# A change to a kernel

A Trainium2 kernel in raw Bass. Each change is traced through the code before it is run; then its result is given, and at the end why.

## The inputs

From the reference program:

~~~python
D_MODEL = 2048
BATCH = 1
SEQ = 256
DEPTH = 2
A_WIDTH = D_MODEL // 2
B_WIDTH = D_MODEL - A_WIDTH
A_GROUPS = 8
A_GROUP_DIM = A_WIDTH // A_GROUPS
CHUNK = 128
CONV_WIDTH = 3
ATTN_HEAD_DIM = 128
ATTN_HEADS = D_MODEL // ATTN_HEAD_DIM
DILATED_BRANCHES = ((128, 1), (512, 4), (2048, 16))
ATTN_BLOCK = 128
ROPE_THETA = 10000.0
FFN_DIM = 4 * D_MODEL
N_EVEN = (DEPTH + 1) // 2
N_ODD = DEPTH // 2
RMS_EPS = 1e-6
LN_EPS = 1e-5
ROPE_DIM = 64
Q_BLOCK = 128
NORM_EPS = 1e-6
NEG_INF = -1e30
DA_HEADS = 4
DA_QK_DIM = 64
DA_V_DIM = 128
DA_WIDTH = DA_HEADS * DA_V_DIM
DA_SUBLN_EPS = 1e-5
SW_HEADS = 16
SW_KV_HEADS = 2
SW_HEAD_DIM = 64
SW_WINDOW = 128
SW_WIDTH = SW_HEADS * SW_HEAD_DIM
SW_KV_WIDTH = SW_KV_HEADS * SW_HEAD_DIM
MLA_HEADS = 4
MLA_NOPE_DIM = 128
MLA_ROPE_DIM = 64
MLA_V_DIM = 128
MLA_Q_RANK = 512
MLA_KV_RANK = 512
MLA_WIDTH = MLA_HEADS * MLA_V_DIM
D_MIX = DA_WIDTH + SW_WIDTH + MLA_WIDTH
D_IN = 5952
_drawn_inputs = setup_inputs
def setup_inputs(seed=0):
    out = dict(first_inputs(seed))
    for name, value in second_inputs(seed + 1).items():
        if name != "x":
            out[name + "_2"] = value
    return out
def setup_inputs(seed=0):
    import zlib
    import numpy as np
    out = dict(_drawn_inputs(seed))
    spreads = {}
    factors = {'pre_norm_w_2': 3.189,
     'post_norm_w_2': 4.845,
     'diff_lambda_q1_2': 3.382,
     'diff_lambda_k1_2': 3.653,
     'diff_lambda_q2_2': 8.0,
     'diff_lambda_k2_2': 4.761,
     'diff_subln_w_2': 8.0,
     'sink_logits_2': 7.836,
     'mla_q_norm_w_2': 8.0,
     'mla_kv_norm_w_2': 8.0}
    for name, (base, spread) in spreads.items():
        noise = np.random.default_rng([zlib.crc32(name.encode()), seed]).standard_normal(out[name].shape)
        drawn = base * np.exp(spread * noise) if base else spread * noise
        out[name] = jnp.asarray(drawn.astype(out[name].dtype))
    for name, factor in factors.items():
        out[name] = (out[name] * factor).astype(out[name].dtype)
    return out
~~~

## The kernel

This version passes the check below. Parts that the changes do not touch are left out, as marked.

~~~python
import math
import numpy as np
import concourse.bass as bass
from concourse import mybir
from contextlib import ExitStack
F32 = mybir.dt.float32
F32R = mybir.dt.float32r
I32 = mybir.dt.int32
ACT = mybir.ActivationFunctionType
ALU = mybir.AluOpType
AXIS_X = mybir.AxisListType.X
P = 128
TOKENS = 256
TB = TOKENS // P
D = 2048
KB = D // P
UNITS = 16
LAYERS = 2
A_BLOCKS = 8
WIDE = 4 * P
KT_WIDE = UNITS // 4
HALF_CHUNKS = [(0, 2), (2, 4)]
WARM = 11
# ... lines 24 to 29 stand in the diff
N_QKV = 3 * HEADS
N_DA = 4 * DA_HEADS
N_KV = 4
N_SW = 2 * SW_BLOCKS
N_LATENT = 8
N_MLA = 2 * MLA_HEADS
N_LAYER2 = N_DA + N_KV + N_SW + N_LATENT + N_MLA + N_OUT
# ... lines 37 to 42 left out
C_LAYER2 = C_MLP1 + N_MLP
# ... lines 44 to 52 left out
LOADED = CHUNKS + AHEAD
# ... lines 54 to 58 left out
LATENT = 4
COLS = 3 * P
NORMS = 6
G_PRE = 0
# ... lines 63 to 73 left out
def build(nc, stream, x_t, x_rows, columns, gains_post, lambdas, w_spatial, b_spatial, positions, tables, out):
    ctx = ExitStack()
    with ctx:
        def sb(name, shape, dt=F32):
            return ctx.enter_context(nc.sbuf_tensor(name, shape, dt))
        sems = {}
        def sem(name):
            if name not in sems:
                sems[name] = ctx.enter_context(nc.semaphore(name))
# ... lines 83 to 90 stand in the diff
        with nc.sbuf_tensor("x_squares", [P, KB, TOKENS], F32) as x_squares, \
                nc.sbuf_tensor("x_in", [P, KB, TOKENS], F32) as x_in:
            pass
        inner = sb("inner", [P, KB, 2, TOKENS], F32R)
# ... lines 95 to 106 left out
        ident = consts[:, 0:P]
# ... lines 108 to 113 left out
        rope2 = sb("rope2", [P, 2, TOKENS])
        rope_s = sb("rope_s", [P, 2, TOKENS])
        y = sb("y", [P, 2, TOKENS])
        scaled = sb("scaled", [P, 2, TOKENS])
# ... lines 118 to 122 left out
        scale_pre = sb("scale_pre", [P, TOKENS])
        scale_lat = sb("scale_lat", [P, 2, TOKENS])
        swapped = sb("swapped", [P, TOKENS])
        turned = sb("turned", [P, TOKENS])
        q_t = sb("q_t", [P, TOKENS])
        k_t = sb("k_t", [P, TOKENS])
        v_t = sb("v_t", [P, TOKENS])
        v_four = sb("v_four", [P, TB, WIDE])
# ... lines 131 to 136 stand in the diff
        gate = sb("gate", [P, TOKENS])
        diff_gates = [gate[:, :], rope_q[:, 0, :]]
        tanh_g = sb("tanh_g", [P, TOKENS])
        prob = sb("prob", [P, 2, COLS])
        prob_t = sb("prob_t", [P, 2, COLS])
# ... lines 142 to 148 stand in the diff
            return small[:, 2 * bank:2 * bank + 2] if t is None else small[:, 2 * bank + t:2 * bank + t + 1]
        def denom(bank, t=None):
            return small[:, 4 + 2 * bank:6 + 2 * bank] if t is None else small[:, 4 + 2 * bank + t:5 + 2 * bank + t]
        def inverse(bank, t=None):
# ... lines 153 to 155 left out
        mean_of, root_of = small[:, 16:18], small[:, 18:20]
        av_moments, av_var, av_root = small[:, 20:24], small[:, 24:26], small[:, 26:28]
        post_sums = sums[:, 0:TB * GROUPS].rearrange("p (n g) -> p n g", n=TB)
        pre_sums = sums[:, 8:8 + TB * GROUPS].rearrange("p (n g) -> p n g", n=TB)
        post_part, post_mean, post_root = sums[:, 16:18], sums[:, 18:20], sums[:, 20:22]
# ... lines 161 to 166 stand in the diff
        score = [psum_bank(f"score{i}") for i in range(2)]
        head_out = psum_bank("head_out")
        extra = psum_bank("extra")
# ... lines 170 to 172 left out
        high_ready, low_ready = sem("high_ready"), sem("low_ready")
        product_done, summed = sem("product_done"), sem("summed")
# ... lines 175 to 178 left out
        def at(value):
            return max(value, 0)
        def rows(n):
            return slice(n * P, (n + 1) * P)
# ... lines 183 to 190 left out
        def _(sp):
            def load(c):
                sp.dma_start(raw[:, c % 4, :], stream[c]).then_inc(landed[c % 4], 16)
# ... lines 194 to 197 left out
            def load_input(i):
                blocks = slice(KT_WIDE * i, KT_WIDE * (i + 1))
                sp.dma_start(x_in[:, blocks, :], x_t[:, blocks, :]).then_inc(sem(f"x_landed_{i}"), 16)
# ... lines 201 to 232 left out
        def _(pe):
# ... lines 234 to 240 left out
            def product(c, s, x, units=UNITS, hooks=None, bank=None, freed=None, order=None, flip=False, first=True,
                        last=True):
                order = order or list(range(units))
                first_of[0] = None if flip or not first else order[0]
                def high_pass():
                    pe.wait_ge(high_ready, c + 1)
                    for kt in order:
                        if hooks and kt in hooks:
                            hooks[kt]()
                        mm = high_unit(s, kt, x, bank, flip and kt == order[-1])
                    return mm
                def low_pass():
                    pe.wait_ge(low_ready, c + 1)
                    for kt in order:
                        mm = low_unit(s, kt, x, not flip and last and kt == order[-1], flip and kt == order[0], bank)
                    return mm
                pe.wait_ge(summed, at(c - 3) if freed is None else freed)
                if flip:
                    low_pass()
                    mm = high_pass()
                else:
                    high_pass()
                    mm = low_pass()
                mm.then_inc(product_done, 1)
# ... lines 265 to 279 left out
            def wide_low(c, i, s, x, bank, units=range(KT_WIDE), low=None):
                pe.wait_ge(*(low or (low_ready, c + 1)))
                for a in units:
                    kt = KT_WIDE * i + a
                    for n in range(TB):
                        mm = nc.tensor.matmul(acc[bank + n][:, :], x[:, kt, 0, n * P:(n + 1) * P],
                                              w_low[:, s, a * WIDE:(a + 1) * WIDE], start=False, stop=(kt == KB - 1),
                                              skip_group_check=True)
# ... lines 288 to 372 left out
            def input_group(c, n, banks, out0):
# ... lines 374 to 386 left out
                one_half(c, 0, 1, xs, banks, ready=first(1), hooks={fourth: lambda: turn_rows(m, 3)}, low_last=False)\
                    .then_inc(product_done, 1)
                one_half(c + 1, 1, 1, xs, banks, ready=first(1), low_last=False,
                         hooks={4: lambda: turn_rows(m, 4), 8: lambda: turn_rows(m, 5)}).then_inc(product_done, 1)
# ... lines 391 to 398 left out
            def spread(r):
                pe.wait_ge(sem("root_ready"), r + 1)
                for n in range(TB):
                    mm = nc.tensor.transpose(extra[:, n * P:(n + 1) * P], root_of[:, n:n + 1].to_broadcast([P, P]), ident)
                mm.then_inc(sem("spread_done"), 1)
            def scores(u, bank, pairs, q_ready):
                q_ready()
                pe.wait_ge(sem("prob_t_ready"), at(u - 1))
# ... lines 407 to 410 left out
                mm.then_inc(sem("scores_done"), 1)
            def turn_prob(u, bank, count=1):
                pe.wait_ge(sem("prob_ready"), u + count)
# ... lines 414 to 426 stand in the diff
                    pe.wait_ge(sem("v_four_ready"), TB * four + TB)
                pe.wait_ge(sem(free), at(o))
# ... lines 429 to 434 left out
            def mlp_section(c0, split0, n, r, m, off, out0):
                def turn_up():
                    for half in range(TB):
                        pe.wait_ge(sem("up_squared"), TB * (m // 2) + half + 1)
# ... lines 439 to 465 left out
            for _ in range(WARM):
                nc.tensor.matmul(extra[:, 0:TOKENS], kr_pair[:, 0, 0:P], kr_pair[:, 1, :], start=True, stop=True,
                                 skip_group_check=True)
# ... lines 469 to 511 left out
            def dilated_scores(hd):
                def ready():
                    pe.wait_ge(sem("rotated"), 2 * hd + 2)
# ... lines 515 to 517 left out
            for i in range(HEADS // 4):
# ... lines 519 to 523 left out
                else:
                    pe.wait_ge(summed, c - 2)
# ... lines 526 to 547 left out
            out_section(C_OUT1, 2, 80, ((2, 3), (0, 1)), C_OUT1 - 2, 5 * FINAL_GROUPS, hooks={
                0: {2: lambda: dilated_weigh(hd - 1), 6: lambda: dilated_scores(hd)},
# ... lines 550 to 556 stand in the diff
                        pe.wait_ge(sem("rotated"), rot0 + 2 * hd + 2)
                    for j in range(2):
                        a = j * (P // 2)
                        scores(u0 + 2 * hd + j, j, [(q_t[a:a + P // 2, :], k_t[a:a + P // 2, :])], ready)
# ... lines 561 to 567 stand in the diff
                        pe.wait_ge(sem("scale_ready"), 5 + 3 * l)
                    for n in range(TB):
                        mm = nc.tensor.transpose(extra[:, rows(n)], head_rows[:, rows(n)], ident)
# ... lines 571 to 573 left out
                def diff_weigh(hd):
                    values = v_four[:, :, hd * P:(hd + 1) * P]
                    pe.wait_ge(sem("prob_t_ready"), u0 + 2 * hd + 2)
                    pe.wait_ge(sem("v_four_ready"), TB * (HEADS // 4 + 2 * l + 1))
                    pe.wait_ge(sem("out_read"), o0 + hd)
# ... lines 579 to 585 left out
                for hd in range(DA_HEADS):
                    for j in range(3):
# ... lines 588 to 599 left out
                            diff_scores(hd)
                        if j == 2 and hd > 0:
# ... lines 602 to 614 stand in the diff
                def window_weigh(b):
                    for j in range(2):
                        a = j * (P // 2)
                        weigh(u0 + 8 + 2 * b + j, j, vw_nat, source0 + DA_HEADS + b, part=(a, a + P // 2),
                              free="source_ready")
                def window(i, first):
                    for g in range(2):
                        b, c = 2 * i + g, c0 + N_DA + N_KV + 4 * i + 2 * g
                        lone = first and g == 0
                        product(c, 2 * g, xs)
                        product(c + 1, 2 * g + 1, xs, hooks={13: lambda: diff_out(DA_HEADS - 1)} if lone
                                else {14: lambda: window_turns(b - 1)})
# ... lines 627 to 633 stand in the diff
                window(0, True)
                for i in range(1, SW_BLOCKS // 2):
                    window(i, False)
                def latent_stat(k):
# ... lines 638 to 646 stand in the diff
                    if i == LATENT:
                        latent_stat(0)
                def latent_products(c, s, where, base, freed, hook=None):
                    pe.wait_ge(high_ready, c + 1)
                    pe.wait_ge(*freed)
                    pe.wait_ge(sem("latent_ready"), 2 * LATENT * (l + 1))
                    for m in range(len(where)):
                        for kt in range(LATENT):
                            w = w_high[:, s, (LATENT * m + kt) * P:(LATENT * m + kt + 1) * P]
                            for part in range(2):
                                nc.tensor.matmul(where[m], w, latent[:, base[m] + kt, part, :],
                                                 start=(m % 2 == 0 and kt == 0 and part == 0), stop=False,
                                                 skip_group_check=True)
                    if hook:
                        hook()
                    pe.wait_ge(low_ready, c + 1)
# ... lines 663 to 667 left out
                    mm.then_inc(product_done, 1)
                def halves(*banks):
                    return [acc[b][:, a:a + TOKENS] for b in banks for a in (0, TOKENS)]
                def latent_values(c, s, banks, hook):
                    pe.wait_ge(high_ready, c + 1)
# ... lines 673 to 677 left out
                    pe.wait_ge(low_ready, c + 1)
# ... lines 679 to 681 left out
                    mm.then_inc(product_done, 1)
# ... lines 683 to 685 left out
                            pe.wait_ge(sem("rotated"), rot0 + 19 + hd // 2)
# ... lines 687 to 714 left out
        def _(act):
# ... lines 716 to 719 left out
            def ahead(c, s, units=UNITS):
                high(c + AHEAD, (s + AHEAD) % 4, units)
# ... lines 722 to 725 left out
            def passage(m, c, last_sum, gain_read):
                def turn(k):
# ... lines 728 to 731 left out
                    for b in range(KT_WIDE):
                        kt = KT_WIDE * j + b
                        nc.scalar.activation(xs[:, kt, 0, rows(n)], turn_banks[k % 3][:, b * P:(b + 1) * P], ACT.Copy,
                                             scale=column(G_PRE + KB * (m + 1) + kt)).then_inc(sem("xs_high"), 1)
# ... lines 736 to 792 left out
                act.wait_ge(sem("source_ready"), src + 1)
# ... lines 794 to 832 left out
            def swap(rot, c, s, half, to=swapped, free=None):
                act.wait_ge(summed, c + 1)
                act.wait_ge(sem("rot_sin"), at(rot) if free is None else free)
                exchange(y[:, s % 2, :], half, to)
            def exchange(src, half, to=swapped):
                for a in range(0, P, half):
                    b = a + half if (a // half) % 2 == 0 else a - half
                    cp = nc.scalar.activation(to[a:a + half, :], src[b:b + half, :], ACT.Copy)
                cp.then_inc(sem("swapped_ready"), 1)
# ... lines 842 to 849 left out
            def copy_prob(u, bank, count=1):
# ... lines 851 to 860 stand in the diff
            def input_high(a, b):
                for kt in range(a, b):
                    nc.scalar.activation(xs[:, kt, 0, :], x_in[:, kt, :], ACT.Copy, scale=column(G_PRE + kt))\
                        .then_inc(sem("xs_high"), 1)
            def half_high(c, p):
                a, b = HALF_CHUNKS[p]
                act.wait_ge(landed[c] if p else sem(f"half_landed_{c}"), 16)
                nc.scalar.activation(w_high[:, c, a * WIDE:b * WIDE], raw[:, c, a * WIDE:b * WIDE], ACT.Copy)\
                    .then_inc(high_ready if p else sem("half_high"), 1)
# ... lines 870 to 885 left out
            def gelu_av(g):
                act.wait_ge(product_done, 4 * g + 4)
                act.wait_ge(sem("root_ready"), 1)
                for n in range(TB):
                    nc.scalar.activation(a_v[:, n, g * WIDE:(g + 1) * WIDE], acc[2 * g + n][:, :], ACT.Gelu_apprx_tanh,
                                         scale=root_of[:, n:n + 1]).then_inc(sem("av_copied"), 1)
# ... lines 892 to 902 left out
                        act.wait_ge(sem("source_ready"), at(2 * j))
# ... lines 904 to 925 left out
            def copy_four(i, banks, r, done, free):
                act.wait_ge(product_done, done)
                act.wait_ge(sem("root_ready"), r + 1)
                act.wait_ge(sem("head_done"), free)
# ... lines 930 to 962 left out
            head_high(hd)
# ... lines 964 to 970 stand in the diff
                    nc.scalar.activation(tanh_g[:, :], scaled[:, 1, :], ACT.Tanh, scale=0.5)\
# ... lines 972 to 980 left out
                ahead(c0 + 2, 2)
                ahead(c0 + 3, 3)
                copy_four(HEADS // 4 + 2 * l, (0, 1), 4 + 7 * l, c0 + 4, done0)
                for hd in range(DA_HEADS):
# ... lines 985 to 1012 stand in the diff
                        copy_prob(u0 + 8 + 2 * b + j, j)
                def window(i, first):
                    for g in range(2):
                        b, c = 2 * i + g, c0 + N_DA + N_KV + 4 * i + 2 * g
# ... lines 1017 to 1023 stand in the diff
                            window_copies(b - 1)
                        ahead(c + 1, 2 * g + 1)
                        gate_tanh(DA_HEADS + b)
                        if lone:
# ... lines 1028 to 1036 left out
                for i in range(N_LATENT):
# ... lines 1038 to 1041 left out
                    nc.scalar.activation(latent[:, i, 0, :], scaled[:, i % 2, :], ACT.Copy,
                                         scale=latent_gain(l, i)).then_inc(sem("latent_high"), 1)
                    if i % LATENT > 1:
                        act.wait_ge(sem("latent_added"), (2 * l + i // LATENT) * (LATENT - 1) + i % LATENT - 1)
                    elif i or l:
                        act.wait_ge(sem("latent_added"), (2 * l + i // LATENT) * (LATENT - 1))
                    nc.scalar.activation(latent_sq[:, i % 2, :], scaled[:, i % 2, :], ACT.Square)\
# ... lines 1049 to 1054 stand in the diff
                for pair in range(2):
                    act.wait_ge(product_done, c + 2)
                    act.wait_ge(sem("rot_sin"), rot0 + 18 + pair)
# ... lines 1058 to 1086 left out
        def _(pool):
            def root(r, used, count):
                pool.wait_ge(sem("mean_ready"), r + 1)
                pool.wait_ge(sem(used), count)
                nc.gpsimd.tensor_tensor(root_of, mean_of, minus_half[:, :], ALU.pow).then_inc(sem("root_ready"), 1)
# ... lines 1092 to 1134 left out
        def _(dve):
# ... lines 1136 to 1140 left out
            def ahead(c, s, units=UNITS):
                low(c + AHEAD, (s + AHEAD) % 4, units)
            def sum_halves(c, s, bank=None, count=1):
                dve.wait_ge(product_done, c + 1)
                V.tensor_reduce(y[:, s % 2, :],
                                acc[s if bank is None else bank][:, :].rearrange("p (a t) -> p t a", a=2),
                                AXIS_X, ALU.add)\
                    .then_inc(summed, count)
            def scale_by(to, c, s, scale, done):
                dve.wait_ge(summed, c + 1)
                V.tensor_tensor(to, y[:, s % 2, :], scale, ALU.mult).then_inc(sem(done), 1)
            def mean(r, count, eps, stat_sem, value):
                dve.wait_ge(sem(stat_sem), value)
                dve.wait_ge(sem("root_ready"), at(r))
# ... lines 1155 to 1242 left out
                dve.wait_ge(sem("root_ready"), r)
# ... lines 1244 to 1283 left out
                dve.wait_ge(sem("root_ready"), r + 1)
                for n in range(TB):
                    V.tensor_scalar(v_four[:, n, :], acc[2 - off + n][:, :], root_of[:, n:n + 1], 0.0, ALU.mult, ALU.max)\
                        .then_inc(*((summed, KT_WIDE) if n else (sem("source_ready"), KT_WIDE)))
# ... lines 1288 to 1300 left out
                            .then_inc(sem("source_ready"), 1)
# ... lines 1302 to 1349 left out
            def rotate_cos(c, s, table):
                dve.wait_ge(summed, c + 1)
                V.tensor_tensor(scaled[:, 0, :], y[:, s % 2, :], table[:, 0, :], ALU.mult).then_inc(sem("rot_cos"), 1)
            def rotate(rot, cos, table, to, free):
                dve.wait_ge(sem("swapped_ready"), rot + 1)
                V.tensor_tensor(turned[:, :], swapped[:, :], table[:, 1, :], ALU.mult).then_inc(sem("rot_sin"), 1)
                dve.wait_ge(sem("rot_sin"), rot + 1)
                dve.wait_ge(sem("rot_cos"), cos + 1)
                free()
                V.tensor_tensor(to[:, :], scaled[:, 0, :], turned[:, :], ALU.add).then_inc(sem("rotated"), 1)
            def mask_max(u, bank, mask, scale, neg_sink=None):
                dve.wait_ge(sem("scores_done"), u + 1)
# ... lines 1362 to 1467 left out
                V.tensor_tensor(source[:, 0, :], scaled[:, 0, :], q_t[:, :], ALU.mult).then_inc(sem("source_ready"), 1)
# ... lines 1469 to 1479 left out
                V.tensor_tensor(source[:, 1, :], k_t[:, :], turned[:, :], ALU.mult).then_inc(sem("source_ready"), 1)
# ... lines 1481 to 1549 left out
            for i in range(HEADS // 4):
# ... lines 1551 to 1562 left out
                for g in range(4):
                    hd, cq, s = 4 * i + g, c + 4 + 2 * g, 2 * g % 4
                    def free():
                        dve.wait_ge(sem("scores_done"), hd)
# ... lines 1567 to 1597 left out
            link(V.tensor_scalar(rope2[:, 1, :], rope2[:, 1, :], column(SIGN), None, ALU.mult))
            dve.wait_ge(sem("sinks_ready"), 1)
            dve.wait_ge(sem("gains_ready"), 1)
# ... lines 1601 to 1607 stand in the diff
                def gate_in(c, s, g):
                    if g:
                        dve.wait_ge(sem("tanh_ready"), gate0 + g)
                    scale_by(scaled[:, 1, :], c, s, scale_pre[:, :], "gate_scaled")
                def gate_out(g, to=gate[:, :], used=0):
                    dve.wait_ge(sem("tanh_ready"), gate0 + g + 1)
                    dve.wait_ge(sem("source_ready"), 144 + gate0 + g - used)
                    V.scalar_tensor_tensor(out=to, in0=tanh_g[:, :], scalar=1.0, in1=scaled[:, 1, :],
                                           op0=ALU.add, op1=ALU.mult).then_inc(sem("gate_ready"), 1)
                def diff_finish(hd):
                    dve.wait_ge(sem("head_turned"), DA_HEADS * l + hd + 1)
                    dve.wait_ge(sem("gate_ready"), gate0 + hd + 1)
                    V.scalar_tensor_tensor(out=source[:, 0, :], in0=extra[:, 0:TOKENS], scalar=subln_gain[:, l:l + 1],
                                           in1=diff_gates[hd % 2], op0=ALU.mult, op1=ALU.mult)\
                        .then_inc(sem("source_ready"), 1)
                def finish(g, done, gate_of=gate[:, :]):
# ... lines 1624 to 1626 left out
                    V.scalar_tensor_tensor(out=source[:, 0, :], in0=head_out[:, 0:TOKENS], scalar=0.5, in1=gate_of,
                                           op0=ALU.mult, op1=ALU.mult).then_inc(sem("source_ready"), 1)
                def combine(hd):
                    u = u0 + 2 * hd
                    dve.wait_ge(sem("exp_ready"), 2 * u + 4)
                    V.reciprocal(small[:, 8:12], small[:, 4:8]).then_inc(sem("inverse_ready"), 2)
                    dve.wait_ge(sem("inverse_ready"), u + 2)
                    V.tensor_scalar(inverse(1), inverse(1), lam[:, l:l + 1], None, ALU.mult).then_inc(sem("lam_inverse"), 1)
                    dve.wait_ge(sem("lam_inverse"), DA_HEADS * l + hd + 1)
# ... lines 1636 to 1638 left out
                    dve.wait_ge(sem("second_scaled"), DA_HEADS * l + hd + 1)
# ... lines 1640 to 1643 left out
                def diff_mean(hd):
                    dve.wait_ge(sem("head_squared"), DA_HEADS * l + hd + 1)
                    dve.wait_ge(sem("root_ready"), r0 + 1 + hd)
                    V.tensor_scalar(mean_of, head_sums, 1.0 / P, SUBLN_EPS, ALU.mult, ALU.add)\
                        .then_inc(sem("mean_ready"), 1)
                def diff_scale(hd):
                    dve.wait_ge(sem("root_ready"), r0 + 2 + hd)
# ... lines 1651 to 1659 left out
                for hd in range(DA_HEADS):
                    c, s, p = c0 + 4 + 3 * hd, 3 * hd % 4, 3 * hd
                    def free():
                        dve.wait_ge(sem("scores_done"), u0 + 2 * hd)
# ... lines 1664 to 1669 stand in the diff
                        diff_gate_out(hd - 1)
                        combine(hd - 1)
# ... lines 1672 to 1677 left out
                    rotate_cos(c + 1, s + 1, rope_s)
                    if hd > 1:
                        diff_finish(hd - 2)
# ... lines 1681 to 1693 stand in the diff
                sum_halves(c, 0)
                rotate_cos(c, 0, rope_s)
                diff_mean(hd - 1)
                diff_gate_out(hd)
# ... lines 1698 to 1732 stand in the diff
                        gate_in(c + 1, 1, DA_HEADS + b)
                        if lone:
                            diff_finish(DA_HEADS - 1)
# ... lines 1736 to 1742 left out
                        for j in range(2):
                            normalise(u0 + 8 + 2 * b + j, j, sink=16 * l + 2 * b + j)
                        split_low(split0 + DA_HEADS + b - 1, DA_HEADS + b - 1, 0)
# ... lines 1746 to 1751 stand in the diff
                    if i > 1:
                        dve.wait_ge(sem("latent_squared"), N_LATENT * l + i - 1)
# ... lines 1754 to 1761 left out
                    V.scalar_tensor_tensor(out=latent[:, i, 1, :], in0=scaled[:, i % 2, :], scalar=latent_gain(l, i),
                                           in1=latent[:, i, 0, :], op0=ALU.mult, op1=ALU.subtract)\
# ... lines 1764 to 1769 stand in the diff
                        scale_out(5 + 3 * l, scale_lat[:, 0, :])
                        scaled_tables(rope2, rope_q, scale_lat[:, 0, :], "rope_q_scaled", l + 1)
# ... lines 1772 to 1777 left out
                def mla_gate_out(hd):
                    gate_out(12 + hd, mla_gates[hd % 2], int(hd > 0))
                def mla_ropes():
                    dve.wait_ge(sem("scores_done"), u0 + 24)
                    for pair in range(2):
                        dve.wait_ge(sem("swapped_ready"), rot0 + 19 + pair)
                        if pair:
                            dve.wait_ge(sem("rotated"), rot0 + 19)
                        V.tensor_tensor(turned[:, :], swapped[:, :], rope_q[:, 1, :], ALU.mult).then_inc(sem("rot_sin"), 1)
                        V.tensor_tensor(scaled[:, 0, :], acc[1][:, pair * TOKENS:(pair + 1) * TOKENS], rope_q[:, 0, :],
                                        ALU.mult).then_inc(summed if pair else sem("qr_cos"), 1)
                        dve.wait_ge(*((summed, c + 2) if pair else (sem("qr_cos"), l + 1)))
                        dve.wait_ge(sem("rot_sin"), rot0 + 19 + pair)
                        V.tensor_tensor(mla_qr[pair], scaled[:, 0, :], turned[:, :], ALU.add).then_inc(sem("rotated"), 1)
                def mla_nopes(k, first, banks):
                    dve.wait_ge(product_done, c + k + 1)
                    dve.wait_ge(sem("scores_done"), u0 + 24 + first)
# ... lines 1795 to 1803 left out
                    split_low(split0 + 12 + hd, 12 + hd, 0)
                c = c + N_LATENT
# ... lines 1806 to 1813 stand in the diff
                mla_nopes(2, 0, (2, 3))
# ... lines 1815 to 1845 left out
def weight_stream(w_in_ab, w_out_ab, w_qkv, w_o, w_up, w_down, w_in_2, w_uq_2, w_ukv_2, w_out_2):
    stream = np.zeros((LOADED, P, UNITS, P), np.float32)
    at = [0]
    def put(columns):
        stream[at[0]] = columns.reshape(UNITS, P, P).transpose(1, 0, 2)
        at[0] += 1
    def blocks(w, first, count=1, width=P):
        for i in range(count):
            put(w[:, first + width * i:first + width * (i + 1)])
    def wide(w, first):
        for i in range(4):
            rows = w[i * WIDE:(i + 1) * WIDE, first:first + WIDE].reshape(KT_WIDE, P, WIDE)
# ... lines 1858 to 1861 left out
    for first in range(width, 2 * width, WIDE):
# ... lines 1863 to 1881 left out
        for hd in range(4 * i, 4 * i + 4):
# ... lines 1883 to 1887 left out
    half = P // 2
    for layer in range(LAYERS):
        w = w_in_2[layer]
        wide(w, 1024)
        for hd in range(DA_HEADS):
# ... lines 1893 to 1902 stand in the diff
                                    w[:, first + half * (8 + b):first + half * (9 + b)]], 1))
        blocks(w, 4352, LATENT)
        blocks(w, 4864, LATENT)
# ... lines 1906 to 1915 left out
        stream[at[0]] = values.reshape(KT_WIDE, P, WIDE).transpose(1, 0, 2).reshape(P, UNITS, P)
# ... lines 1917 to 1946 left out
def shape_tables():
    t, s = np.arange(TOKENS)[:, None], np.arange(TOKENS)[None, :]
    back = t - s
    count = sum(((back >= 0) & (back % dilation == 0) & (back // dilation <= window // dilation)).astype(int)
# ... lines 1951 to 1956 left out
    half = P // 2
# ... lines 1958 to 1990 left out
~~~

## The check

Each version is built for the chip and then run in the instruction-level simulator with its race detector on. The run must end, and the outputs must be finite and agree with the reference within bounds. A version can fail by a data race, a semaphore race, a deadlock, NaN or inf, wrong values, a read of memory that it has not written, or a refusal by the build. The simulator fills memory that was never written with NaN and refuses most reads of bytes that still belong to an earlier tile.

## Change 1, to the kernel above

~~~diff
--- before.py
+++ after.py
@@ -24,6 +24,9 @@
 HEADS = 16
 FFN_QUARTERS = 4
 DA_HEADS, SW_BLOCKS, MLA_HEADS = 4, 8, 4
+V_AND_KEY = P + P // 2
+PIECES = [(0, 6), (6, 11), (11, 16)]
+PIECE_UNITS = [9, 8, 8]
 N_MIX0 = 5 * A_BLOCKS
 N_OUT = KB
 N_MLP = FFN_QUARTERS * 2 * KB
@@ -83,8 +86,8 @@
             return sems[name]
         with nc.sbuf_tensor("raw", [P, 4, UNITS * P], F32) as raw:
             pass
-        w_low = sb("w_low", [P, 4, UNITS * P], F32R)
-        w_high = sb("w_high", [P, 4, UNITS * P], F32R)
+        w_parts = sb("w_parts", [P, 2, 4, UNITS * P], F32R)
+        w_low, w_high = w_parts[:, 0], w_parts[:, 1]
         with nc.sbuf_tensor("input_blocks", [P, 3 * KB // 4, 2, TOKENS], F32), nc.sbuf_tensor("gain", [P, D], F32) as gain:
             pass
         xs = sb("xs", [P, KB, 2, TOKENS], F32R)
@@ -131,6 +134,7 @@
         v_nat = v_four[:, :, 0:P]
         kw_t = sb("kw_t", [P, TOKENS])
         vw_nat = sb("vw_nat", [P, TB, P])
+        key_rows = v_t
         kr_pair = sb("kr_pair", [P, 2, TOKENS])
         mla_q, mla_k = [q_t[:, :], v_t[:, :]], [k_t[:, :], rope_s[:, 0, :]]
         mla_qr = [kw_t[:, :], rope_s[:, 1, :]]
@@ -142,7 +146,7 @@
         conv_in = prob[:, 0, 0:TOKENS + 2]
         bn = prob[:, 1, 0:TB * 12].rearrange("p (n k f) -> p n k f", n=TB, k=2)
         lam_vectors = prob_t[:, :, 0:256]
-        small = sb("small", [P, 74])
+        small = sb("small", [P, 76])
         sums = sb("sums", [P, 28])
         minus_half = sb("minus_half", [P, TB])
         def neg_max(bank, t=None):
@@ -161,6 +165,7 @@
         pre_total, post_three, head_sums = sums[:, 22:24], sums[:, 24:26], sums[:, 26:28]
         lam_dot, lam_exp, lam = small[:, 28:32], small[:, 32:36], small[:, 36:38]
         subln_gain, neg_sinks, unused = small[:, 38:40], small[:, 40:72], small[:, 72:74]
+        pre_root = small[:, 74:76]
         def psum_bank(name):
             return ctx.enter_context(nc.psum_tensor(name, [P, 512], F32))
         acc = [psum_bank(f"acc{i}") for i in range(4)]
@@ -414,13 +419,26 @@
                 for lo, to in ((0, 0), (P, P), (2 * P, 2 * P)):
                     mm = nc.tensor.transpose(score[bank][:, to:to + P], prob[:, bank, lo:lo + P], ident)
                 mm.then_inc(sem("prob_turned"), count)
-            def turn_value(v, taken):
-                pe.wait_ge(sem("v_scaled"), v + 1)
-                pe.wait_ge(sem("source_ready"), taken)
+            def turn_key(l):
+                pe.wait_ge(sem("key_rows_ready"), 4 * (l + 1))
+                pe.wait_ge(sem("source_ready"), 144 + 16 * l + DA_HEADS)
                 for n in range(TB):
-                    mm = nc.tensor.transpose(extra[:, TOKENS + n * P:TOKENS + (n + 1) * P],
-                                             v_t[:, n * P:(n + 1) * P], ident)
-                mm.then_inc(sem("v_turned"), 1)
+                    mm = nc.tensor.transpose(extra[:, rows(n)], key_rows[:, rows(n)], ident)
+                mm.then_inc(sem("key_turned"), 1)
+            def value_and_key(c, s, piece):
+                pe.wait_ge(high_ready, c + 1)
+                pe.wait_ge(low_ready, c + 1)
+                first, end = PIECES[piece]
+                for kt in range(first, end):
+                    a = (kt - first) * V_AND_KEY
+                    for n in range(TB):
+                        nc.tensor.matmul(acc[1 + n][:, 0:2 * V_AND_KEY].rearrange("p (a f) -> p a f", a=2),
+                                         xs[:, kt, 0, rows(n)], w_parts[:, :, s, a:a + V_AND_KEY],
+                                         start=(kt == 0), stop=False, skip_group_check=True)
+                        mm = nc.tensor.matmul(acc[1 + n][:, 0:V_AND_KEY], xs[:, kt, 1, rows(n)],
+                                              w_high[:, s, a:a + V_AND_KEY], start=False, stop=(kt == KB - 1),
+                                              skip_group_check=True)
+                mm.then_inc(product_done, 1)
             def weigh(u, bank, values, o, four=None, part=(0, P), count=1, free="out_read"):
                 pe.wait_ge(sem("prob_t_ready"), u + count)
                 if four is not None:
@@ -550,7 +568,7 @@
                 1: {3: lambda: turn_prob(hd, hd % 2), 4: lambda: dilated_weigh(hd)}})
             mlp_section(C_MLP1, 96, 3, 3, 3, 0, 6 * FINAL_GROUPS)
             for l in range(LAYERS):
-                c0, u0, o0, v0, r0 = C_LAYER2 + N_LAYER2 * l, 16 + 28 * l, 16 + 4 * l, l, 4 + 7 * l
+                c0, u0, o0, r0 = C_LAYER2 + N_LAYER2 * l, 16 + 28 * l, 16 + 4 * l, 4 + 7 * l
                 rot0, source0 = 32 + 20 * l, 144 + 16 * l
                 def diff_scores(hd):
                     def ready():
@@ -561,7 +579,7 @@
                 def diff_out(hd):
                     pe.wait_ge(sem("out_read"), o0 + hd + 1)
                     if hd == DA_HEADS - 1:
-                        pe.wait_ge(sem("v_ready"), l + 1)
+                        pe.wait_ge(sem("v_ready"), TB * (l + 1))
                     if hd:
                         pe.wait_ge(sem("source_ready"), 144 + 16 * l + hd)
                     else:
@@ -602,13 +620,13 @@
                             diff_weigh(hd - 1)
                 c, hd = c0 + N_DA, DA_HEADS - 1
                 product(c, 0, xs)
-                product(c + 1, 1, xs)
+                pe.wait_ge(summed, c - 1)
+                value_and_key(c + 1, 1, 0)
+                value_and_key(c + 2, 2, 1)
                 diff_turns(hd)
                 diff_out(hd - 1)
-                product(c + 2, 2, xs, units=UNITS // 2, last=False)
+                value_and_key(c + 3, 3, 2)
                 diff_weigh(hd)
-                turn_value(v0, 144 + 16 * l + hd)
-                product(c + 3, 3, xs[:, UNITS // 2:], units=UNITS // 2, bank=2, first=False)
                 def window_turns(b):
                     for j in range(2):
                         turn_prob(u0 + 8 + 2 * b + j, j)
@@ -627,7 +645,7 @@
                         if not lone:
                             window_weigh(b - 1)
                         def ready():
-                            pe.wait_ge(sem("rotated"), rot0 + 11 + b)
+                            pe.wait_ge(sem("rotated"), rot0 + 10 + b)
                         for j in range(2):
                             a = j * (P // 2)
                             scores(u0 + 8 + 2 * b + j, j, [(q_t[a:a + P // 2, :], kw_t[a:a + P // 2, :])], ready)
@@ -638,9 +656,13 @@
                     pe.wait_ge(sem("latent_added"), (2 * l + k + 1) * (LATENT - 1))
                     pe.wait_ge(sem("scale_ready"), 5 + 3 * l + k)
                     column_sums(squares[:, 0:TOKENS], True, True).then_inc(sem("latent_counted"), 1)
+                def spread_latent():
+                    pe.wait_ge(sem("rotated"), rot0 + 18)
+                    spread(r0 + 5)
                 c = c0 + N_DA + N_KV + N_SW
                 for i in range(N_LATENT):
-                    hooks = {1: {14: lambda: window_turns(SW_BLOCKS - 1)}, LATENT + 2: {4: lambda: spread(r0 + 5)}}
+                    hooks = {1: {14: lambda: window_turns(SW_BLOCKS - 1)}, 2: {8: lambda: turn_key(l)},
+                             LATENT + 2: {4: spread_latent}}
                     product(c + i, i % 4, xs, hooks=hooks.get(i))
                     if i == 1:
                         window_weigh(SW_BLOCKS - 1)
@@ -851,10 +873,16 @@
                 act.wait_ge(sem("prob_turned"), u + count)
                 nc.scalar.activation(prob_t[:, bank, :], score[bank][:, 0:COLS], ACT.Copy)\
                     .then_inc(sem("prob_t_ready"), count)
-            def copy_value(v, to):
-                act.wait_ge(sem("v_turned"), v + 1)
-                nc.scalar.activation(to[:, :, :], extra[:, TOKENS:].rearrange("p (n f) -> p n f", n=TB), ACT.Copy)\
-                    .then_inc(sem("v_ready"), 1)
+            def value_and_key_rows(l, c):
+                act.wait_ge(sem("pre_root_kept"), l + 1)
+                for n in range(TB):
+                    act.wait_ge(summed, c + 2 + 2 * n)
+                    nc.scalar.activation(vw_nat[:, n, :], y[:, n, 0:P], ACT.Copy, scale=pre_root[:, n:n + 1])\
+                        .then_inc(sem("v_ready"), 1)
+                    for half in range(2):
+                        to = n * P + half * (P // 2)
+                        nc.scalar.activation(key_rows[:, to:to + P // 2], y[:, n, P:V_AND_KEY], ACT.Copy,
+                                             scale=pre_root[:, n:n + 1]).then_inc(sem("key_rows_ready"), 1)
             act.dma_start(col[:, :], columns).then_inc(sem("columns_landed"), 16)
             act.wait_ge(sem("half_set"), 1)
             nc.scalar.activation(squares[:, 0:TB], minus_half[:, :], ACT.Copy)
@@ -964,7 +992,7 @@
             out_section(C_OUT1, 2, ((2, 3), (0, 1)), 5 * FINAL_GROUPS, C_MLP1)
             mlp_section(C_MLP1, 80, 3, 6 * FINAL_GROUPS)
             for l in range(LAYERS):
-                c0, u0, o0, v0 = C_LAYER2 + N_LAYER2 * l, 16 + 28 * l, 16 + 16 * l, l
+                c0, u0 = C_LAYER2 + N_LAYER2 * l, 16 + 28 * l
                 rot0, gate0, src0, done0, r0 = 32 + 20 * l, 16 * l, 144 + 16 * l, 16 + 24 * l, 4 + 7 * l
                 def gate_tanh(g):
                     act.wait_ge(sem("gate_scaled"), gate0 + g + 1)
@@ -985,28 +1013,27 @@
                     c, s = c0 + 4 + 3 * hd, 3 * hd % 4
                     ahead(c, s)
                     swap(rot0 + 2 * hd, c, s, 32)
-                    ahead(c + 1, (s + 1) % 4)
+                    ahead(c + 1, (s + 1) % 4, PIECE_UNITS[0] if hd == DA_HEADS - 1 else UNITS)
                     if hd > 0:
                         diff_copy(hd - 1)
                     swap(rot0 + 2 * hd + 1, c + 1, s + 1, 32)
                     if hd > 1:
                         split_high(src0 + hd - 2, hd - 2, 0)
-                    ahead(c + 2, (s + 2) % 4, UNITS // 2 if hd == DA_HEADS - 1 else UNITS)
+                    ahead(c + 2, (s + 2) % 4, PIECE_UNITS[1] if hd == DA_HEADS - 1 else UNITS)
                     gate_tanh(hd)
                     if hd > 0:
                         diff_square(hd - 1)
                     for j in range(2):
                         exp_scores(u0 + 2 * hd + j, j)
                 c, hd = c0 + N_DA, DA_HEADS - 1
-                ahead(c, 0, UNITS // 2)
+                ahead(c, 0, PIECE_UNITS[2])
                 swap(rot0 + 8, c, 0, 32)
                 ahead(c + 1, 1)
                 diff_copy(hd)
                 split_high(src0 + hd - 1, hd - 1, 0)
                 ahead(c + 2, 2)
                 diff_square(hd)
-                copy_value(v0, vw_nat)
-                swap(rot0 + 9, c + 3, 2, 32)
+                value_and_key_rows(l, c)
                 ahead(c + 3, 3)
                 def window_copies(b):
                     for j in range(2):
@@ -1017,7 +1044,7 @@
                         lone = first and g == 0
                         if not lone:
                             ahead(c, 2 * g)
-                        swap(rot0 + 10 + b, c, 2 * g, 32)
+                        swap(rot0 + 9 + b, c, 2 * g, 32)
                         if lone:
                             ahead(c, 2 * g)
                         else:
@@ -1049,6 +1076,10 @@
                         .then_inc(sem("latent_squared"), 1)
                     if i == 1:
                         split_high(src0 + 11, 11, 0)
+                    if i == 2:
+                        act.wait_ge(sem("key_turned"), l + 1)
+                        act.wait_ge(sem("rot_sin"), rot0 + 17)
+                        exchange(extra[:, 0:TOKENS], 32)
                 c = c + N_LATENT
                 ahead(c, 0)
                 gate_tanh(12)
@@ -1601,7 +1632,7 @@
             out_section(C_OUT1, 2, ((2, 3), (0, 1)), 5 * FINAL_GROUPS, 3, C_MLP1)
             mlp_section(C_MLP1, 96, 60, 3, 3, 0, 6 * FINAL_GROUPS, 4)
             for l in range(LAYERS):
-                c0, u0, v0, r0 = C_LAYER2 + N_LAYER2 * l, 16 + 28 * l, l, 4 + 7 * l
+                c0, u0, r0 = C_LAYER2 + N_LAYER2 * l, 16 + 28 * l, 4 + 7 * l
                 rot0, gate0, split0, done0 = 32 + 20 * l, 16 * l, 160 + 16 * l, 16 + 24 * l
                 cos0 = 32 + 18 * l
                 four_chunks(c0, 4 + 3 * l, rope2, "rope2_scaled", l + 1, 2)
@@ -1664,6 +1695,9 @@
                     if hd:
                         sum_halves(c, s)
                         rotate_cos(c, s, rope_s)
+                    if hd == 1:
+                        dve.wait_ge(sem("root_ready"), r0 + 1)
+                        V.tensor_copy(pre_root, root_of).then_inc(sem("pre_root_kept"), 1)
                     if hd > 1:
                         diff_mean(hd - 2)
                     if hd > 0:
@@ -1681,13 +1715,13 @@
                     rotate(rot0 + 2 * hd + 1, cos0 + 2 * hd + 1, rope_s, k_t, free)
                     if hd == 0:
                         ahead(c, s)
-                    ahead(c + 1, (s + 1) % 4)
+                    ahead(c + 1, (s + 1) % 4, PIECE_UNITS[0] if hd == DA_HEADS - 1 else UNITS)
                     if hd > 1:
                         split_low(split0 + hd - 2, hd - 2, 0)
                     sum_halves(c + 2, (s + 2) % 4, bank=2 if p == 0 else None)
                     gate_in(c + 2, s, hd)
                     diff_maxima(hd)
-                    ahead(c + 2, (s + 2) % 4, UNITS // 2 if hd == DA_HEADS - 1 else UNITS)
+                    ahead(c + 2, (s + 2) % 4, PIECE_UNITS[1] if hd == DA_HEADS - 1 else UNITS)
                 c, hd = c0 + N_DA, DA_HEADS - 1
                 def all_scored():
                     dve.wait_ge(sem("scores_done"), u0)
@@ -1698,35 +1732,30 @@
                 combine(hd)
                 diff_scale(hd - 1)
                 rotate(rot0 + 8, cos0 + 8, rope_s, kw_t, all_scored)
-                ahead(c, 0, UNITS // 2)
-                sum_halves(c + 1, 1)
-                dve.wait_ge(sem("v_turned"), v0)
-                scale_by(v_t[:, :], c + 1, 1, scale_pre[:, :], "v_scaled")
+                ahead(c, 0, PIECE_UNITS[2])
                 diff_finish(hd - 1)
                 ahead(c + 1, 1)
                 split_low(split0 + hd - 1, hd - 1, 0)
                 ahead(c + 2, 2)
+                dve.wait_ge(product_done, c + 4)
+                for n in range(TB):
+                    V.tensor_reduce(y[:, n, 0:V_AND_KEY],
+                                    acc[1 + n][:, 0:2 * V_AND_KEY].rearrange("p (a f) -> p f a", a=2), AXIS_X, ALU.add)\
+                        .then_inc(summed, 1 + n)
                 diff_mean(hd)
-                sum_halves(c + 3, 2, count=2)
-                rotate_cos(c + 3, 2, rope_s)
                 diff_scale(hd)
-                dve.wait_ge(sem("swapped_ready"), rot0 + 10)
-                V.tensor_tensor(turned[:, :], swapped[:, :], rope_s[:, 1, :], ALU.mult).then_inc(sem("rot_sin"), 1)
-                dve.wait_ge(sem("rot_sin"), rot0 + 10)
-                dve.wait_ge(sem("rot_cos"), cos0 + 10)
-                for i, half in enumerate((slice(0, P // 2), slice(P // 2, P))):
-                    op = V.tensor_tensor(kr_pair[half, i, :], scaled[half, 0, :], turned[half, :], ALU.add)
-                op.then_inc(sem("rotated"), 1)
                 def window(i, first):
                     for g in range(2):
                         b, c = 2 * i + g, c0 + N_DA + N_KV + 4 * i + 2 * g
                         lone = first and g == 0
                         def free():
                             dve.wait_ge(sem("scores_done"), u0 + 8 + 2 * b)
+                        if lone:
+                            dve.wait_ge(sem("key_rows_ready"), 4 * (l + 1))
                         sum_halves(c, 2 * g)
                         rotate_cos(c, 2 * g, rope_s)
                         ahead(c - 1 if lone else c, 3 if lone else 2 * g)
-                        rotate(rot0 + 10 + b, cos0 + 10 + b, rope_s, q_t, free)
+                        rotate(rot0 + 9 + b, cos0 + 9 + b, rope_s, q_t, free)
                         if lone:
                             ahead(c, 2 * g)
                         sum_halves(c + 1, 2 * g + 1)
@@ -1746,6 +1775,17 @@
                 window(0, True)
                 for i in range(1, SW_BLOCKS // 2):
                     window(i, False)
+                def rotate_key():
+                    dve.wait_ge(sem("key_turned"), l + 1)
+                    dve.wait_ge(sem("scores_done"), u0 + 8 + 2 * SW_BLOCKS)
+                    dve.wait_ge(sem("swapped_ready"), rot0 + 18)
+                    V.tensor_tensor(q_t[:, :], extra[:, 0:TOKENS], rope2[:, 0, :], ALU.mult).then_inc(sem("rot_cos"), 1)
+                    V.tensor_tensor(turned[:, :], swapped[:, :], rope2[:, 1, :], ALU.mult).then_inc(sem("rot_sin"), 1)
+                    dve.wait_ge(sem("rot_sin"), rot0 + 18)
+                    dve.wait_ge(sem("rot_cos"), cos0 + 18)
+                    for i, half in enumerate((slice(0, P // 2), slice(P // 2, P))):
+                        op = V.tensor_tensor(kr_pair[half, i, :], q_t[half, :], turned[half, :], ALU.add)
+                    op.then_inc(sem("rotated"), 1)
                 c = c0 + N_DA + N_KV + N_SW
                 for i in range(N_LATENT):
                     sum_halves(c + i, i % 4)
@@ -1764,6 +1804,8 @@
                         .then_inc(sem("latent_ready"), 1)
                     if i == 1:
                         split_low(split0 + 11, 11, 0)
+                    if i == 2:
+                        rotate_key()
                     if i == LATENT:
                         mean(r0 + 5, LATENT * P, NORM_EPS, "latent_counted", 2 * l + 1)
                     if i == LATENT + 1:
@@ -1806,8 +1848,8 @@
                 dve.wait_ge(sem("latent_squared"), N_LATENT * (l + 1))
                 mla_gate_in(0, 0, 0)
                 mean(r0 + 6, LATENT * P, NORM_EPS, "latent_counted", 2 * l + 2)
+                mla_gate_out(0)
                 ahead(c, 0)
-                mla_gate_out(0)
                 mla_ropes()
                 scale_out(6 + 3 * l, scale_lat[:, 1, :])
                 ahead(c + 1, 1)
@@ -1893,10 +1935,11 @@
             for first in (0, 512, 1536):
                 blocks(w, first + P * hd)
         blocks(w, 3072)
-        blocks(w, 3200)
-        rope_key = np.concatenate([w[:, 5376:5440]] * 2, 1)
-        for rows in (rope_key[:D // 2], rope_key[D // 2:]):
-            put(np.concatenate([rows, np.zeros((D // 2, P), np.float32)]))
+        value_and_key = np.concatenate([w[:, 3200:3328], w[:, 5376:5440]], 1).reshape(KB, P, V_AND_KEY)
+        for first, end in PIECES:
+            rows = value_and_key[first:end].transpose(1, 0, 2).reshape(P, -1)
+            stream[at[0]].reshape(P, UNITS * P)[:, :rows.shape[1]] = rows
+            at[0] += 1
         for b in range(SW_BLOCKS):
             for first in (2048, 3328):
                 put(np.concatenate([w[:, first + half * b:first + half * (b + 1)],
~~~

### Trace

1. Inventory by hunk.
 - Constants: `V_AND_KEY` = 192, three pieces of 6, 5 and 5 k-blocks, and unit counts 9, 8, 8.
 - `w_low` and `w_high` become halves of one `w_parts`.
 - `key_rows` aliases `v_t`. `small` grows to 76 with `pre_root` = columns 74:76.
 - PE: `turn_value` goes; `turn_key` (`extra[:, 0:256]`) and `value_and_key` (`acc[1]`, `acc[2]`) come. `v_ready` becomes TB*(l+1), the window's `rotated` drops by one, and there are hooks at latents 2 and 6.
 - ACT: `value_and_key_rows`, new unit counts, swap indices down by one, an `exchange` from `extra` at latent 2.
 - DVE: `pre_root` copy, new reduces into `y`, `rotate_key`, `mla_gate_out(0)` moved before `ahead(c, 0)`.
 - Stream: three packed chunks.

2. Does `w_low` still sit where `raw` was? `raw` is released after taking 4*2048*4 = 32 KiB per partition. `w_parts` is the next allocation and its index 0 is its first 32 KiB, so that half takes the place the old `w_low` took; index 1 follows as `w_high` did. Total bytes are unchanged, and `small` grows by 8 bytes.

3. Do packed weights match the matmul? Piece 0 holds 6*192 = 1152 columns = 9 units; pieces 1 and 2 hold 960, within 8 units = 1024. `reshape(KB, P, V_AND_KEY)`, then a transpose to (P, block, 192), puts block kt at `(kt - first) * V_AND_KEY`. The moving operand is [128, 2, 192], 384 columns with a later step of 8192 elements inside a partition; the output is 384 fp32 = 1536 bytes, one bank.

4. Accumulation: `start=(kt == 0)` only on the first matmul in each of `acc[1]`, `acc[2]`. It covers all 384 columns, so x_low*w_high at kt 0 adds onto 0:192. The Trainium skill's PSUM page says that the starting matmul clears the bits of its bank and overwrites, later ones adding where the bits are set; the two banks do not disturb each other. Columns 192:384 get no `stop`, which that page says has no observable effect. The sum over a=2 gives xh*wl + xh*wh + xl*wh.

5. Are the right chunks made narrow? The old half chunks c0+18 and c0+19 came from `ahead` at c0+15 and c0+16, so AHEAD is 3. At hd=3, c = c0+13: `ahead(c + 1` makes c0+17 with 9 units, `ahead(c + 2` c0+18 with 8, and `ahead(c, 0, PIECE_UNITS[2])` c0+19 with 8, on both ACT and DVE. Slots 1, 2, 3 match the PE calls. The bodies of `high` and `low` are left out, so how they treat 9 units is not shown.

6. Are `acc[1]` and `acc[2]` free? Chunks c0+13 and c0+14 used banks 1 and 2. `pe.wait_ge(summed, c - 1)` is c0+15, which chunk c0+14's sum reaches. Afterwards DVE adds 1 then 2 to `summed`: c0+17 goes to c0+18, then c0+20, the old total. Product c0+21 in bank 1 waits for c0+18 and c0+22 in bank 2 for c0+19; each comes after its reduce.

7. Can `y` be overwritten early? `y[:, 0]` of chunk c0+16 was read by ACT's swap, and DVE's `rotate(rot0 + 8` waits for it before the reduces. `y[:, 1]` last held c0+15, read by DVE's `gate_in(c + 2, s, hd)`; ACT's tanh follows that read, and `diff_gate_out(hd)` waits for `tanh_ready` before the reduces. ACT reads the new rows after `summed` c+2 and c+4. The next write, `sum_halves(c, 2 * g)` in the lone window, follows `key_rows_ready` 4*(l+1). Both n give 2 increments each, 4 a layer; the value copy of each n precedes its key copies on ACT's FIFO.

8. Is `pre_root` the right root? `copy_four` takes index r0 = 4+7*l, ready at r0+1, as the copy awaits. The next root needs `mean_ready` from `diff_mean(0)`, which DVE issues at hd=2, after the copy at hd=1. ACT waits for `pre_root_kept` l+1. For l=1, DVE's copy follows layer 0's `key_rows_ready` wait. Tokens lie on partitions, so the per-partition scale is the right factor, and the key then needs unscaled `rope2`, which `rotate_key` uses.

9. Circular waits around the kv chunks? PE needs low of c0+17 and c0+18, both issued in the hd=3 trip, then `diff_turns(3)` and `diff_out(2)`. Piece 2 needs low of c0+19, after `combine(3)` and `rotate(rot0 + 8`; these need scores 3, exps and product c0+16, all issued earlier by PE. DVE's `diff_finish(2)` needs `diff_out(2)`, ahead of piece 2. The wait for c+4 needs piece 2, whose operands exist by then. `diff_mean(3)` needs `diff_weigh(3)` and ACT's square, neither of which awaits the value rows. No cycle among the printed lines.

10. Rotation counters. The windows now use indices rot0+9 to rot0+16 and the key is number 17. `swapped_ready`, `rot_sin` and `rotated` reach rot0+18 after it; MLA waits for rot0+18+pair and rot0+19+pair as before. `rot_cos`: 9 + 8 + 1 = 18 = the step in `cos0`. Window b=0 makes `rotated` rot0+10, which `ready` awaits; b=7 makes rot0+17, which the key's exchange awaits on `rot_sin`.

11. Who else uses `extra`? `turn_key` waits for `source_ready` 144+16*l+4, the increment of `diff_finish(3)`, the last reader. ACT then reads it; DVE reads it only after `swapped_ready` rot0+18, so the two readers do not share the bank in time. The next to write `extra[:, 0:TOKENS]` is `spread_latent`, guarded by `rotated` rot0+18. If `column_sums` writes `extra` too (its body is left out), `latent_stat(0)` waits for three adds, which need square 3. That needs latent 3's scaling, issued on DVE after `rotate_key`. Ordered either way.

12. Other bytes of the key path. `q_t` is overwritten after `scores_done` u0+24, when window 7's scores are in. `v_t` is PE's second MLA query, used only after `turn_key`. `diff_out(3)` awaits both value copies before window weighing reads `vw_nat`. `kr_pair` is written after `rot_sin` and `rot_cos` and read after `rotated` rot0+19 or more. DVE has one PSUM input per instruction. At latent 2, PE's turn comes inside product c+2, which DVE's sum already awaits, and ACT's exchange needs nothing after `rotate_key`.

13. Moved `mla_gate_out(0)`: it waits for tanh 12, which ACT issues after `ahead(c, 0)`, making high of c+3 from slot 3, freed by the last latent. DVE's low of c+3 is not needed for that tanh, and source 12 was produced around latent 1. No block.

14. Removed names: `v_scaled` and `v_turned` lose writers and waiters together; `o0` on ACT has no printed reader, though some of its lines are left out. No fault is found. The riskiest access is the reuse of `extra[:, 0:TOKENS]` for the key, closed by `pe.wait_ge(sem("source_ready"), 144 + 16 * l + DA_HEADS)` before it and `pe.wait_ge(sem("rotated"), rot0 + 18)` after it. The forecast is a pass; what remains open is the hidden handling of 9 units.

Verdict before the run: it passes the check (chance of passing: 85 in 100).

### Result

The version passed the check. It also gave the right result on a Trainium2 chip.

## Why change 1 passed

A near version failed with a data race:

~~~text
PsumBankConflict: PSUM bank conflict (core 0): DVE READ(extra) and the earlier Activation READ(extra) both use PSUM bank 7, partitions 0-31, and nothing orders them: the earlier instruction is Activation instruction #1127 and engine DVE is only synchronized with Activation instructions through #1124.
Prior Instruction I-20974 : ACT Activation out=[dt.float32@swapped_set+8192:[[256, 32], [1, 256]]] in=[dt.float32@extra_set:[[512, 32], [1, 256]], 0, 1, 0] func=ActivationFunctionType.Copy 
[cut]
~~~

From that version to this one:

~~~diff
--- before.py
+++ after.py
@@ -1779,6 +1779,6 @@
                     dve.wait_ge(sem("key_turned"), l + 1)
                     dve.wait_ge(sem("scores_done"), u0 + 8 + 2 * SW_BLOCKS)
+                    dve.wait_ge(sem("swapped_ready"), rot0 + 18)
                     V.tensor_tensor(q_t[:, :], extra[:, 0:TOKENS], rope2[:, 0, :], ALU.mult).then_inc(sem("rot_cos"), 1)
-                    dve.wait_ge(sem("swapped_ready"), rot0 + 18)
                     V.tensor_tensor(turned[:, :], swapped[:, :], rope2[:, 1, :], ALU.mult).then_inc(sem("rot_sin"), 1)
                     dve.wait_ge(sem("rot_sin"), rot0 + 18)
~~~

The easiest place to break is `rotate_key` on DVE. After `turn_key` puts the key in `extra[:, 0:TOKENS]`, two engines read that bank: ACT through `exchange(extra[:, 0:TOKENS], 32)` and DVE through `V.tensor_tensor(q_t[:, :], extra[:, 0:TOKENS], rope2[:, 0, :], ALU.mult)`. Neither writes it, so no data dependency calls for an order. The deciding rule is on the PSUM page: two engines in the same bank and 32-partition quadrant at once collide, ScalarE and VectorE reads included. The message enforces it as `PsumBankConflict`.

The line that keeps it right is `dve.wait_ge(sem("swapped_ready"), rot0 + 18)` above the `q_t` product. `exchange` increments once, on its last copy. Swaps rot0+0 to rot0+16 make 17, so count 18 is the key's.

The near version had the same wait one line lower, after the `extra` read. There `key_turned` ordered DVE behind PE and `scores_done` protected `q_t`, but nothing ordered DVE behind ACT's copies. The message names that pair: DVE READ(extra) against Activation #1127 (I-20974), an ACT Copy from `extra` to `swapped`, bank 7, partitions 0-31, with DVE synchronized only through #1124. Moving the wait up removes the overlap.

The trace in hindsight. The forecast was right. Step 11 decided it: it asks who else uses `extra` and closes ACT against DVE with `swapped_ready` rot0+18, the very line whose place the near version had wrong. Step 14, ranking the riskiest access, quotes the `source_ready` and `rotated` waits instead; those guard `extra` before and after its use, not between the two readers. One clause is false: step 9 counts the exps among what PE issued, but ACT issues them in `exp_scores`, in its hd=3 trip; its finding of no cycle stands. Step 5 left the bodies of `high` and `low` open with 9 units, and step 11 the body of `column_sums`; the simulator pass settles both for this version there, and the chip run gave the right result. Step 13 leaned partly on left-out lines for source 12.

To carry over. When a change makes ACT and DVE both read one PSUM bank, check that a wait on the first engine's completion stands before the second engine's first read of that bank, even though both only read.
